# A change to a kernel

A Trainium2 kernel in raw Bass. Each change is traced through the code before it is run; then its result is given, and at the end why.

## The inputs

From the reference program:

~~~python
D_MODEL = 1024
BATCH = 1
SEQ = 256
DEPTH = 1
PLE_DIM = 256
HEAD_DIM = 64
A_Q_HEADS = 8
A_KV_HEADS = 2
A_GROUP = A_Q_HEADS // A_KV_HEADS
A_WINDOW = 128
B_HEADS = 8
B_PATTERNS = ((128, 1), (512, 4), (2048, 16))
N_HEADS_TOTAL = A_Q_HEADS + B_HEADS
A_Q = A_Q_HEADS * HEAD_DIM
A_KV = A_KV_HEADS * HEAD_DIM
B_W = B_HEADS * HEAD_DIM
D_IN = A_Q + 2 * A_KV + 3 * B_W
D_MIX = A_Q + B_W
D_FF = 2816
NUM_BUCKETS = 32
MAX_DISTANCE = 2048
BLOCK = 128
EPS = 1e-6
NEG_INF = -1e30
DEPTH_2 = 2
CTX_LEN = 256
GRID_W = 64
N_HEADS = 8
N_KV_HEADS = 2
KV_GROUP = N_HEADS // N_KV_HEADS
HEAD_DIM_2 = 128
ATTN_WIDTH = N_HEADS * HEAD_DIM_2
KV_WIDTH = N_KV_HEADS * HEAD_DIM_2
ROPE_AXIS_DIM = HEAD_DIM_2 // 2
ROPE_THETA = 10000.0
Q_BLOCK = 128
HYENA_WIDTH = D_MODEL // 2
HYENA_PROJ = 3 * HYENA_WIDTH
SHORT_CONV = 3
FILTER_EMB = 33
FILTER_BANDS = (FILTER_EMB - 1) // 2
FILTER_HIDDEN = 64
FILTER_OUT_GAIN = 0.05
DECAY_TARGET = 1e-2
FAST_DECAY_PCT = 0.3
SLOW_DECAY_PCT = 1.5
def setup_inputs(seed=0):
    out = dict(first_inputs(seed))
    for name, value in second_inputs(seed + 1).items():
        if name != "x":
            out[name + "_2"] = value
    return out
def setup_inputs(seed=0):
    import zlib
    import numpy as np
    out = dict(_drawn_inputs(seed))
    spreads = {}
    factors = {'sinks': 8.0,
     'ffn2_post_g': 3.675,
     'ple_pre_g': 4.846,
     'ctx_2': 3.844,
     'b_mod_2': 4.042,
     'q_norm_2': 8.0,
     'k_norm_2': 8.0,
     'conv_b_2': 8.0,
     'filt_freq_2': 3.848}
    for name, (base, spread) in spreads.items():
        noise = np.random.default_rng([zlib.crc32(name.encode()), seed]).standard_normal(out[name].shape)
        drawn = base * np.exp(spread * noise) if base else spread * noise
        out[name] = jnp.asarray(drawn.astype(out[name].dtype))
    for name, factor in factors.items():
        out[name] = (out[name] * factor).astype(out[name].dtype)
    return out
~~~

## The kernel

This version passes the check below. Parts that the changes do not touch are left out, as marked.

~~~python
from contextlib import ExitStack
import numpy as np
import concourse.bass as bass
from concourse import mybir
F32 = mybir.dt.float32
F32R = mybir.dt.float32r
ALU = mybir.AluOpType
ACT = mybir.ActivationFunctionType
AX = mybir.AxisListType
P = 128
D = 1024
KT = D // P
TX = 256
TB = 2 * TX
# ... lines 15 to 18 left out
RING = 3
AHEAD = 2
# ... lines 21 to 24 left out
HW = 512
HT = HW // P
FH = 64
FE = 33
CTILES = TB // P
MAGIC = 12582912.0
TWO_PI_HI = 6.28125
TWO_PI_LO = 2.0 * np.pi - 6.28125
PI_IN = 3.1415925
# ... lines 34 to 39 left out
def shape_tables():
# ... lines 41 to 56 left out
    row = np.repeat(np.arange(TX // 64, dtype=np.float32), 64)
# ... lines 58 to 67 left out
    lin = np.linspace(0.0, 1.0, TX, dtype=np.float32)[:, None]
# ... lines 69 to 87 left out
def param_rows():
# ... lines 89 to 96 left out
    at, used = {}, []
    for g, names in enumerate(tiles):
        row = 0
# ... lines 100 to 104 left out
PAR_AT, PAR_USED = param_rows()
# ... lines 106 to 110 left out
FIRST, TOTAL = {}, 0
for _name, _n in STAGES:
    FIRST[_name] = TOTAL
# ... lines 114 to 116 left out
MODC = 24
MODS = 2 * MODC
# ... lines 119 to 128 left out
def lin(i, step, const):
    return const if i is None else i * step + const
def steps(eng, stage, body, tail=0):
# ... lines 132 to 138 stand in the diff
    if turns:
        with eng.Fori(0, turns) as i:
            for u in range(3):
                body(i, head + u, c0 + head + u)
    for j in range(n - tail, n):
        body(None, j, c0 + j)
def two_blocks_kernel(nc, d):
    with ExitStack() as ctx:
        sems = {}
        def S(name):
            if name not in sems:
                sems[name] = ctx.enter_context(nc.semaphore(name))
            return sems[name]
        K = 1024
# ... lines 153 to 155 left out
        def at(name, shape, off, dt=F32):
            assert off + 4 * int(np.prod(shape[1:])) <= slab, name
            return nc.alloc_sbuf_tensor_at(name, shape, dt, offset=base + off)
# ... lines 159 to 170 left out
        DFT = at("DFT", [P, 2, 2, TB], 120 * K)
        IDFT = at("IDFT", [P, CTILES, TX], 128 * K)
        KR = at("KR", [P, 2, 2, TX], 132 * K)
        KIZ = at("KIZ", [P, 2, 2, TX], 136 * K)
        KRX = at("KRX", [P, 2, TX], 140 * K)
        ROT = at("ROT", [P, P], 142 * K)
        HHI, HLO = at("HHI", [P, HT, TB], 120 * K, F32R), at("HLO", [P, HT, TB], 132 * K, F32R)
        A = 144 * K
# ... lines 179 to 184 left out
        SQ1, SQ2 = at("SQ1", [P, KT, TX], A), at("SQ2", [P, KT, TB], A)
# ... lines 186 to 189 left out
        KS = at("KS", [P, TX], A + 23 * K)
        SB1 = [at(f"SB1{i}", [P, 4, TX], A + (24 + 6 * i) * K) for i in range(2)]
        SB0 = [at(f"SB0{i}", [P, 4, P], A + (28 + 6 * i) * K) for i in range(2)]
        PT1 = [at(f"PT1{i}", [P, 4, 3 * P], A + (36 + 6 * i) * K) for i in range(2)]
        QKV = at("QKV", [P, 12, TB], A)
        VT2 = at("VT2", [P, 8, P], A + 24 * K)
        HSQ = at("HSQ", [P, 2, TB], 192 * K)
        PB = at("PB", [P, 2, 2, TB], A + 32 * K)
        PT2 = at("PT2", [P, 2, 4, TX], A + 40 * K)
        BR = at("BR", [P, 2, TX], 196 * K)
# ... lines 200 to 207 stand in the diff
        YS = at("YS", [P, 2, CTILES, TX], A + 32 * K)
        VTT = at("VTT", [P, 2, HW], 124 * K)
        A2HI, A2LO = at("A2HI", [P, KT, TB], A + 16 * K, F32R), at("A2LO", [P, KT, TB], A + 32 * K, F32R)
        MG = at("MG", [P, KT, TB], A)
        YF, OUTS = at("YF", [P, KT, TX], A + 16 * K), at("OUTS", [P, 2, D], A + 24 * K)
# ... lines 213 to 218 left out
        PAR = at("PAR", [P, 4, P], 202 * K)
# ... lines 220 to 233 left out
        PS = ctx.enter_context(nc.psum_tensor("PS", [P, 8, 512], F32))
        bias_rows = nc.dram_tensor("bias_rows", (16, 384), F32).ap()
        def par(name, first=0, n=1):
            g, row, rows = PAR_AT[name]
            return PAR[:, g, row + first:row + first + n]
# ... lines 239 to 242 left out
        def ring1(j):
            return PS[:, 4 + j % 3, :].rearrange("p (t n) -> p t n", t=2)
# ... lines 245 to 251 stand in the diff
        def acc(m, n):
            return PS[:, m, :] if n == TB else PS[:, m // 2, m % 2 * TX:m % 2 * TX + TX]
        def acc_ready(eng, stage, inst, m, n):
# ... lines 255 to 261 stand in the diff
            return PS[:, STAT_BANK[n_norm], 0:P * t]
        def load_rows(eng, name):
            g, row, rows = PAR_AT[name]
            src = d[name]
            dims = " ".join("abc"[:len(src.shape)])
            flat = src.rearrange(f"{dims} -> ({dims})") if len(src.shape) > 1 else src
            width = FH if g == 3 else P
            eng.dma_start(GS[row:row + rows, g, 0:width], flat.rearrange("(r n) -> r n", n=width)).then_inc(S(f"in_par{g}"), 16)
        block = ctx.enter_context(nc.Block())
        @block.sync
        def _(sp):
            def load(i, c, src, dst, half=lambda ap, t: ap[:, t * (ap.shape[1] // 2):(t + 1) * (ap.shape[1] // 2), :]):
                if c >= RING:
                    sp.wait_ge(S("lo_done"), lin(i, 3, c - RING + 1))
                for t in range(2):
                    sp.dma_start(half(dst(RAW[:, c % RING, :]), t), half(src, t)).then_inc(S(f"raw{c % RING}"), 16)
            def cols(w, n_first, k=KT, width=2 * P):
                return w.rearrange("(k p) n -> p k n", p=P)[:, :, bass.ds(n_first, width)]
            def by_k(k):
                return lambda r: r.rearrange("p (k n) -> p k n", k=k)
            def mod_load(t):
                if mod_slot(t) >= 5 and mod_turns(t) == 1:
                    sp.wait_ge(S("pe_done"), FIRST["b1_out"])
# ... lines 285 to 292 left out
                src = d["w_mod_2"][layer][P * k:P * k + P, 2048 * r:2048 * r + 2048]
                sp.dma_start(MRAW[mod_slot(t)][:, :, :], src.rearrange("p (b n) -> p b n", b=4)).then_inc(S(f"mod_raw{mod_slot(t)}"), 16)
            def gate_up(stage, w, layer=None):
                view = w.rearrange("(k p) (t n) -> p k t n", p=P, t=2)
                def body(i, j, c):
                    if c == 1:
                        sp.wait_ge(S("in_par0"), 16 * sum(at[0] == 0 for at in PAR_AT.values()))
                    load(i, c, view[:, :, :, bass.ds(lin(i, 3 * P, j * P), P)],
                         lambda r: r.rearrange("p (k t n) -> p k t n", k=KT, t=2), lambda ap, t: ap[:, :, t, :])
                    if layer == 0 and i is None and j == 1:
                        sp.dma_start(PST[:, :, :], d["p"][0, 0].rearrange("(t p) n -> p t n", p=P)).then_inc(S("in_p"), 16)
                        sp.dma_start(CS[:, :, :], d["ctx_2"][0].rearrange("(t p) n -> p t n", p=P)).then_inc(S("in_ctx"), 16)
                    if layer == 0 and j >= 6:
                        if j < 9:
                            mod_load(j - 6)
                        elif j >= 11:
                            mod_load(j - 8)
                    if layer == 1 and j == 0:
                        for t in range(31, 36):
                            mod_load(t)
                    if layer == 1 and 7 <= j < 19:
                        mod_load(j + 29)
                if layer is None:
                    steps(sp, stage, body)
                else:
                    for j in range(FT):
                        body(None, j, FIRST[stage] + j)
            def down(stage, w):
                view = w.rearrange("(k p) n -> p k n", p=P)
                def body(i, j, c):
# ... lines 323 to 344 stand in the diff
            down("ffn1_dn", d["ffn1_w_down"][0])
            plain("b1_in", d["w_in"][0])
# ... lines 347 to 352 left out
            down("ffn2_dn", d["ffn2_w_down"][0])
            load(None, FIRST["ple_proj"], d["w_ple_proj"][0].rearrange("(k p) n -> p k n", p=P), by_k(2))
# ... lines 355 to 383 left out
        def _(pool):
# ... lines 385 to 405 left out
            for b in range(2):
                src = bass.AP(tensor=bias_rows.tensor, offset=8 * b * 384, ap=[[1, P], [384, 8], [1, TX]])
                pool.dma_start(BIAS[b][:, :, :], src).then_inc(S("bias_in"), 16)
            def x_update(u):
                for k in range(KT):
                    pool.wait_ge(S("xt"), KT * u + k + 1)
                    pool.tensor_tensor(X[:, k, 0:TX], X[:, k, 0:TX], TU[:, k, :], ALU.add).then_inc(S("xu"), 1)
# ... lines 413 to 427 left out
            x_update(2)
            add_squares(3, 6)
# ... lines 430 to 436 stand in the diff
                        .then_inc(S("h_cos"), 1)
                if layer == 0:
                    ctx_over_rms(1)
        @block.scalar
        def _(act):
            def split_w(i, c):
                if c >= TOTAL:
                    return
                act.wait_ge(S(f"raw{c % RING}"), lin(i, 32, 32 * (c // RING + 1)))
                if c >= RING:
                    act.wait_ge(S("pe_done"), lin(i, 3, c - RING + 1))
                act.activation(WHI[:, c % RING, :], RAW[:, c % RING, :], ACT.Copy).then_inc(S("hi_done"), 1)
            def split_h(i, inst, stage, j, hb, shi, n):
                act.wait_ge(S("h"), lin(i, 6, FT * inst + 2 * j + 2))
                if j >= RING:
                    act.wait_ge(S("pe_done"), lin(i, 3, FIRST[stage] + j - RING + 1))
                act.activation(shi[:, j % RING, :, 0:n], hb[:, bass.ds(lin(i, 6, 2 * j), 2), 0:n], ACT.Copy)\
                   .then_inc(S("hs_hi"), 1)
            def first_hidden(inst, hb, shi, n):
                for j in range(AHEAD):
                    split_h(None, inst, None, j, hb, shi, n)
# ... lines 458 to 463 stand in the diff
                    if i is not None or j + AHEAD < FT // 2:
# ... lines 465 to 470 stand in the diff
                act.activation(RT[:, 0:P * t], stat_row(n_norm, t), ACT.Sqrt, scale=1.0 / D, bias=EPSC[:, 0:1])\
                   .then_inc(S("n_std"), 1)
            def squares(src, dst, ready, ks=range(KT)):
                for k in ks:
                    ready(k)
                    act.activation(dst(k), src(k), ACT.Square).then_inc(S("n_sq"), 1)
            def gained(name, ready):
# ... lines 478 to 480 left out
                for k in range(0, KT, 4):
                    act.activation(SQ1[:, k:k + 4, :], X[:, k:k + 4, 0:TX], ACT.Square).then_inc(S("n_sq"), 4)
            def silus1(stage, inst, pre):
                def body(i, j, c):
                    if i is None and j == FT - 1:
                        first_hidden(inst, HB1, SHI1, TX)
                    split_w(i, c + AHEAD)
                    if i is None and j == 0:
                        norm_std(pre, 2)
                    act.wait_ge(S("gu"), lin(i, 3, FT * inst + j + 1))
                    act.activation(GU[:, j % RING, 0, :], GU[:, j % RING, 0, :], ACT.Silu).then_inc(S("sil"), 1)
                    if inst == 0 and i is None and j == 0:
                        act.wait_ge(S("p_ev"), 1)
                        act.activation(PHI[:, :, :], P32[:, :, :], ACT.Copy).then_inc(S("p_hi"), 1)
# ... lines 495 to 510 left out
            for inst, (pre, post) in enumerate(((0, 1), (4, 5))):
# ... lines 512 to 532 left out
                for g in range(4):
                    s = g % 2
                    act.wait_ge(S("a_nm"), g + 1)
                    for b in range(8):
                        src = SB1[s][:, b, :] if b < 4 else SB0[s][:, b - 4, :]
# ... lines 538 to 549 left out
                act.wait_ge(S("mod_used"), 31)
                for part in range(2):
                    for j in (range(3), range(3, 4))[part]:
                        split_w(None, FIRST["b1_out"] + j + AHEAD)
                    squares(lambda k: FB[:, k, :], lambda k: SQ1[:, k, :], lambda k: act.wait_ge(S("f_ev"), k // 2 + 1),
# ... lines 555 to 576 stand in the diff
            def modulated(n_norm, inst, which, shift, t, ready, squared=0):
                n = P * t
                squares(lambda k: X[:, k, 0:n], lambda k: SQ2[:, k, 0:n], ready, range(squared, KT))
                if t == 4:
                    act.wait_ge(S("n_ss"), n_norm + 1)
                    for g, sem in ((0, "n_stdx"), (TX, "n_std")):
                        act.activation(RT[:, g:g + TX], stat_row(n_norm, t)[:, g:g + TX], ACT.Sqrt, scale=1.0 / D,
                                       bias=EPSC[:, 0:1]).then_inc(S(sem), 1)
                else:
                    norm_std(n_norm, t)
# ... lines 587 to 600 left out
            def ctx_hi(inst, k):
                act.wait_ge(S("xmc"), KT * inst + k + 1)
                act.activation(AHI2[:, k, TX:TB], SQ2[:, k, TX:TB], ACT.Copy).then_inc(S("ctx_hi"), 1)
            for layer in range(2):
# ... lines 605 to 610 left out
                for q in range(6):
                    n = TB if layer == 0 or q >= 4 else TX
                    c = FIRST[f"qkv{layer}"] + q
# ... lines 614 to 628 stand in the diff
                    act.wait_ge(S("h_ss"), 5 * layer + pair + 1)
# ... lines 630 to 632 left out
                for q in range(6):
# ... lines 634 to 639 left out
                    split_w(None, c + AHEAD)
                    act.wait_ge(S("pe_done"), c + 1)
                    for t in range(2):
                        m = 2 * q + t
# ... lines 644 to 651 stand in the diff
                        act.wait_ge(S("h_ss"), 5 * layer + 1)
# ... lines 653 to 658 left out
                for grp in range(nt // TX):
# ... lines 660 to 663 left out
                    act.activation(VTT[:, :, :], PS[:, 0:2, :], ACT.Copy).then_inc(S("y_vt"), 1)
                units = [(0, h) for h in range(NH2)] + ([(1, h) for h in range(NH2)] if layer == 0 else [])
                u0 = 2 * NH2 * layer
                def exps(u):
# ... lines 668 to 670 left out
                    for t in range(2):
                        src = PS[:, 2 * s + t, :] if grp == 0 else PS[:, 2 * s, TX * t:TX * t + TX]
# ... lines 673 to 696 left out
                for j in range(2):
# ... lines 698 to 701 left out
                    src = PS[:, 4 * j:4 * j + 4, 0:nt]
# ... lines 703 to 747 left out
        def _(dve):
            def split_w(i, c):
                if c >= TOTAL:
                    return
                dve.wait_ge(S("hi_done"), lin(i, 3, c + 1))
                dve.tensor_tensor(WLO[:, c % RING, :], RAW[:, c % RING, :], WHI[:, c % RING, :].bitcast(F32), ALU.subtract)\
                   .then_inc(S("lo_done"), 1)
# ... lines 755 to 758 left out
            def first_hidden(inst, hb, shi, slo, n):
                for j in range(AHEAD):
                    split_h(None, inst, j, hb, shi, slo, n)
            def mod_columns():
                g, row, _ = PAR_AT["b_mod_2"]
                rows = PS[:, 5, :].rearrange("p (c b x) -> p b c x", c=4, b=4)
                dve.wait_ge(S("mod_tr"), 1)
                for layer in range(2):
                    bias = PAR[:, g, row + 48 * layer:row + 48 * layer + 48].rearrange("p (r b c) -> p r b c", r=3, b=4)
                    mods = MOD[:, layer, :, :].rearrange("p (r b c) v -> p r b c v", r=3, b=4)
                    for r in range(3):
# ... lines 770 to 780 stand in the diff
            def norm_row(n_norm, t):
                dve.wait_ge(S("n_std"), n_norm + 1)
# ... lines 783 to 790 left out
            def branch(src, gain, inst=None, name=None):
                for k in range(KT):
                    dve.scalar_tensor_tensor(out=TU[:, k, :], in0=src(k), scalar=gain(k), in1=RT[:, 0:TX],
                                             op0=ALU.mult, op1=ALU.mult).then_inc(S("xt"), 1)
# ... lines 795 to 830 left out
            for inst, (pre, post) in enumerate(((0, 1), (4, 5))):
# ... lines 832 to 853 left out
                if inst == 1:
                    dve.wait_ge(S("mod_ev"), 12)
                    for layer, w in ((0, 0), (0, 1), (1, 0), (1, 1)):
                        first, name = ((8, "norm_mix_2"), (32, "norm_ffn_2"))[w]
# ... lines 858 to 865 left out
                def z_tiles(i, j, c):
# ... lines 867 to 873 left out
                    g, row, _ = PAR_AT["b_in"]
# ... lines 875 to 941 left out
                for j in range(4):
                    c = FIRST["b1_out"] + j
                    split_w(None, c + AHEAD)
                    dve.wait_ge(S("pe_done"), c + 1)
                    dve.tensor_tensor(FB[:, 2 * j:2 * j + 2, :], ring1(j), over_tokens(par("b_out", 2 * j, 2), TX), ALU.add)\
                       .then_inc(S("f_ev"), 1)
                norm_row(3, 2)
                dve.wait_ge(S("f_ev"), 4)
                branch(lambda k: FB[:, k, :], lambda k: par("attn_post_g", k), 3, "ffn2_pre_g")
            split_w(None, FIRST["ple_proj"] + AHEAD)
            def embedded(j):
                dve.wait_ge(S("pg_sig"), j + 1)
                dve.tensor_tensor(FB[:, 2 * j:2 * j + 2, :], PG[:, 2 * j:2 * j + 2, :], projected(j), ALU.mult).then_inc(S("f_ev"), 1)
# ... lines 955 to 964 stand in the diff
                dve.tensor_tensor(GU[:, j % RING, :, :], ringp(j), over_tiles(RT[:, 0:TX], 2), ALU.mult).then_inc(S("pg"), 1)
# ... lines 966 to 969 left out
            dve.wait_ge(S("f_ev"), 8)
            branch(lambda k: FB[:, k, :], lambda k: par("ple_post_g", k))
            split_w(None, FIRST["ple_gate"] + 3 + AHEAD)
            def modulated(n_norm, inst, a_inst, which, shift, t):
# ... lines 974 to 985 left out
                for k in range(KT):
                    dve.scalar_tensor_tensor(out=SQ2[:, k, 0:TX], in0=X[:, k, 0:TX], scalar=GM[:, layer, which, k, 0:1],
                                             in1=RT[:, 0:TX], op0=ALU.mult, op1=ALU.mult).then_inc(S("xm"), 1)
                    if k == 6 and halves == 2:
                        dve.wait_ge(S("n_std"), n_norm + 1)
# ... lines 991 to 1001 left out
                       .then_inc(S("ctx_lo"), 1)
# ... lines 1003 to 1037 stand in the diff
                    dve.wait_ge(S("h_std"), 2 * layer + 1)
                    for kv in range(2):
# ... lines 1040 to 1054 left out
                for q in range(6):
# ... lines 1056 to 1061 left out
                    for t in range(2):
# ... lines 1063 to 1066 left out
                        dve.scalar_tensor_tensor(out=y3[:, :, 1:TX], in0=u3[:, :, 0:TX - 1], scalar=par("conv_w_2", 36 * layer + m),
                                                 in1=y3[:, :, 1:TX], op0=ALU.mult, op1=ALU.add).then_inc(S("hy_taps"), 1)
                        dve.wait_ge(S("hy_taps"), 24 * layer + 2 * m + 1)
                        dve.scalar_tensor_tensor(out=y3[:, :, 0:TX - 1], in0=u3[:, :, 1:TX],
                                                 scalar=par("conv_w_2", 36 * layer + 24 + m), in1=y3[:, :, 0:TX - 1],
                                                 op0=ALU.mult, op1=ALU.add).then_inc(S("hy_taps"), 1)
                        if m >= 8:
# ... lines 1074 to 1081 stand in the diff
                rotated(4, 6)
                tq = nt // P
# ... lines 1084 to 1088 left out
                def maxima(u):
# ... lines 1090 to 1092 left out
                    src = PS[:, 2 * s:2 * s + 2, :] if grp == 0 else PS[:, 2 * s, :].rearrange("p (t n) -> p t n", t=2)
                    dve.tensor_reduce(NM[:, s, 2:4], src, AX.X, ALU.max, negate=True).then_inc(S("b_nm"), 1)
# ... lines 1095 to 1241 left out
        def _(pe):
# ... lines 1243 to 1251 left out
            def by_columns(i, c, outs, hi, lo, n, k_tiles=KT, width=2 * P, ready=None, between=None):
                chunk_ready(i, c)
                if ready:
# ... lines 1255 to 1260 left out
                    last.then_inc(S("pe_done"), 1)
# ... lines 1262 to 1267 left out
                last.then_inc(S("pe_done"), 1)
            def by_halves(c, outs, hi, lo, x_lo, ctx_lo):
                chunk_ready(None, c)
                for half, (sem, before) in enumerate((x_lo, ctx_lo)):
                    g = slice(TX * half, TX * half + TX)
                    for k in range(KT):
                        pe.wait_ge(S(sem), before + k + 1)
                        for t, out in enumerate(outs):
# ... lines 1276 to 1281 stand in the diff
                def body(i, j, c):
                    chunk_ready(i, c)
                    pe.wait_ge(S("hs_lo"), lin(i, 3, FT // 2 * inst + j + 1))
                    end = i is None and j == FT // 2 - 1
                    for m in range(KT):
                        for kk in range(2):
                            start = i is None and j == 0 and kk == 0 and (n == TB or m % 2 == 0)
                            last = product(acc(m, n), *weights(c, m, kk, D), shi[:, j % RING, kk, 0:n],
# ... lines 1290 to 1302 stand in the diff
                for q in range(4):
                    last = pe.transpose(PS[:, 5, q * P:q * P + P], MROW[:, q * P:q * P + P], IDENT[:, :])
                last.then_inc(S("mod_tr"), 1)
            def modulation(*ts):
                for t in ts:
# ... lines 1308 to 1313 left out
                    last.then_inc(S("mod_used"), 1)
            def n_stat(n_norm):
                return 4 if n_norm in (8, 9, 10) else 2
            def norm_sums(n_norm, t, src, ks=range(KT)):
                for k in ks:
                    pe.wait_ge(S("n_sq"), KT * n_norm + k + 1)
                    last = pe.matmul(stat_row(n_norm, t), ONES[:, :], src[:, k, 0:P * t], start=k == 0, stop=k == KT - 1)
                    if k == KT - 1:
                        last.then_inc(S("n_ss"), 1)
            def norm_sum_added(count, n_norm):
                pe.wait_ge(S("n_pre"), 3 * count + 3)
                pe.matmul(stat_row(n_norm, 2), ONES[:, :], SQ1[:, 0, :], start=True, stop=True).then_inc(S("n_ss"), 1)
# ... lines 1326 to 1364 left out
            for inst, (pre, post) in enumerate(((0, 1), (4, 5))):
                f = f"ffn{inst + 1}"
                def gate_up(i, j, c):
                    first = i is None and j == 0
# ... lines 1369 to 1475 left out
                for j in range(4):
                    if j >= RING:
                        pe.wait_ge(S("f_ev"), j - RING + 1)
                    out = ring1(j)
                    by_columns(None, FIRST["b1_out"] + j, [out[:, 0, :], out[:, 1, :]], AHI1, ALO1, TX,
                               ready=wait_k("act_lo", 2 * KT) if j == 0 else None,
                               between=(lambda last: norm_sums(3, 2, SQ1, range(4))) if j == 3 else None)
                modulation(31)
                norm_sums(3, 2, SQ1, range(4, KT))
                modulation(32, 33, 34, 35)
# ... lines 1486 to 1491 stand in the diff
                if m == 6:
                    pe.wait_ge(S("n_std"), 6)
# ... lines 1494 to 1535 stand in the diff
                                last = pe.matmul(PS[:, 6 + ct % 2, :], DFT[:, r, t, ct * P:ct * P + P], HF[:, t, r, :],
# ... lines 1537 to 1544 stand in the diff
                        pe.wait_ge(S("qkv_ev"), 6 * layer + q - RING + 1)
                    out = ring2(q, n)
# ... lines 1547 to 1549 left out
                    else:
                        if q == 4 and layer == 1:
# ... lines 1552 to 1558 stand in the diff
                    pe.wait_ge(S("f_fix"), 2 * layer + 2)
                    for kv in range(2):
# ... lines 1561 to 1578 left out
                for q in range(6):
                    if q < RING:
                        pe.wait_ge(S("qkv_ev"), 6 * layer + q + RING + 1)
                    else:
# ... lines 1583 to 1589 stand in the diff
                    elif q >= 3:
# ... lines 1591 to 1761 left out
~~~

## The check

Each version is built for the chip and then run in the instruction-level simulator with its race detector on. The run must end, and the outputs must be finite and agree with the reference within bounds. A version can fail by a data race, a semaphore race, a deadlock, NaN or inf, wrong values, a read of memory that it has not written, or a refusal by the build. The simulator fills memory that was never written with NaN and refuses most reads of bytes that still belong to an earlier tile.

## Change 1, to the kernel above

~~~diff
--- before.py
+++ after.py
@@ -132,7 +132,7 @@
     n, c0 = CHUNKS[stage], FIRST[stage]
     head = 3 + (n - 3 - tail) % 3
     turns = (n - head - tail) // 3
-    if turns < 2:
+    if turns < 2 or stage == "ffn2_dn":
         head, turns, tail = n, 0, 0
     for j in range(head):
         body(None, j, c0 + j)
@@ -200,8 +200,8 @@
         ROPE = at("ROPE", [P, 2, TX], 198 * K)
         FW4, DEC = at("FW4", [FH, 2 * HW], A + 36 * K), at("DEC", [P, 2, HW], A + 32 * K)
         HF = at("HF", [P, 2, 2, HW], A + 40 * K)
-        ZF = at("ZF", [FE, TX], 192 * K)
-        FW = [at(f"FW{i}", [FE if i == 0 else FH, FH], 193 * K + 256 * i) for i in range(3)]
+        ZF = [at("ZF0", [FE, TX], A + 31 * K), at("ZF1", [FE, TX], 192 * K)]
+        FW = [[at(f"FW{l}{i}", [FE if i == 0 else FH, FH], off + 256 * i) for i in range(3)] for l, off in enumerate((129 * K, 193 * K))]
         FU = at("FU", [FH, 4, TX], A + 24 * K)
         HA = at("HA", [FH, 3, TX], A + 28 * K)
         HY = at("HY", [P, 12, TB], A + 24 * K)
@@ -245,7 +245,7 @@
         def projected(b):
             return PS[:, (5, 6, 7, 4)[b], :].rearrange("p (t n) -> p t n", t=2)
         def ringp(j):
-            return PS[:, j % 3, :].rearrange("p (t n) -> p t n", t=2)
+            return PS[:, j % 2, :].rearrange("p (t n) -> p t n", t=2)
         def ring2(j, n):
             s = 2 * (j % 3)
             return PS[:, s:s + 2, :] if n == TB else PS[:, s, :].rearrange("p (t n) -> p t n", t=2)
@@ -255,7 +255,7 @@
             banks = KT if n == TB else KT // 2
             b = m if n == TB else m // 2
             if b < banks - 1:
-                eng.wait_ge(S(f"acc{inst}"), b + 1)
+                eng.wait_ge(S("acc"), (0, 3, 6, 13)[inst] + b + 1)
             else:
                 eng.wait_ge(S("pe_done"), FIRST[stage] + FT // 2)
         def stat_row(n_norm, t):
@@ -323,22 +323,38 @@
                     load(i, c, view[:, bass.ds(lin(i, 6, 2 * j), 2), :], by_k(2))
                     if stage == "ffn1_dn" and i is None and j < 3:
                         mod_load(14 + j)
+                    if stage == "ffn2_dn" and j == 0:
+                        filter_tables(0)
                 steps(sp, stage, body, tail=2)
             def plain(stage, w, first=0):
-                steps(sp, stage, lambda i, j, c: load(i, c, cols(w, lin(i, 6 * P, first + 2 * P * j)), by_k(KT)))
+                def body(i, j, c):
+                    load(i, c, cols(w, lin(i, 6 * P, first + 2 * P * j)), by_k(KT))
+                    if stage == "ple_gate" and j == 2:
+                        dft_table(0)
+                steps(sp, stage, body)
+            def filter_tables(layer):
+                if layer == 0:
+                    sp.wait_ge(S("mod_used"), MODS)
+                for dst, src in ((FW[layer][0][:, :], d["filt_w1_2"][layer]), (ZF[layer][:, :], d["zfeat"]),
+                                 (FW[layer][1][:, :], d["filt_w2_2"][layer]), (FW[layer][2][:, :], d["filt_w3_2"][layer]),
+                                 (FW4[:, :], d["filt_w4_2"][layer]), (DEC[:, :, :], d["decay"].rearrange("(t p) n -> p t n", p=P))):
+                    sp.dma_start(dst, src).then_inc(S("filter"), 16)
+            def dft_table(layer):
+                if layer == 0:
+                    sp.wait_ge(S("pe_done"), FIRST["ple_proj"])
+                sp.dma_start(DFT[:, :, :, :], d["dft"].rearrange("r (t p) n -> p r t n", p=P)).then_inc(S("dft"), 16)
             def tables(layer):
                 if layer == 0:
                     sp.wait_ge(S("xu"), 4 * KT)
                 else:
                     sp.wait_ge(S("xd"), 2 * KT)
                 sp.wait_ge(S("pe_done"), FIRST[f"qkv{layer}"])
-                for dst, src in ((FW[0][:, :], d["filt_w1_2"][layer]), (ZF[:, :], d["zfeat"]),
-                                 (FW[1][:, :], d["filt_w2_2"][layer]), (FW[2][:, :], d["filt_w3_2"][layer]),
-                                 (FW4[:, :], d["filt_w4_2"][layer]), (DEC[:, :, :], d["decay"].rearrange("(t p) n -> p t n", p=P)),
-                                 (DFT[:, :, :, :], d["dft"].rearrange("r (t p) n -> p r t n", p=P)),
-                                 (IDFT[:, :, :], d["idft"].rearrange("(t p) n -> p t n", p=P)),
+                if layer == 1:
+                    filter_tables(1)
+                    dft_table(1)
+                for dst, src in ((IDFT[:, :, :], d["idft"].rearrange("(t p) n -> p t n", p=P)),
                                  (ROPE[:, :, :], d["rope"]), (ROT[:, :], d["rot"])):
-                    sp.dma_start(dst, src).then_inc(S(f"tables{layer}"), 16)
+                    sp.dma_start(dst, src).then_inc(S("tables"), 16)
             sp.dma_start(IDENT[:, :], d["ident"]).then_inc(S("in_ident"), 16)
             sp.dma_start(XS[:, :, :], d["x"][0].rearrange("(t p) n -> p t n", p=P)).then_inc(S("in_x"), 16)
             gate_up("ffn1_gu", d["ffn1_w_gu"][0], 0)
@@ -430,7 +446,7 @@
             x_update(3)
             for layer in range(2):
                 ctx_over_rms(2 * layer)
-                pool.wait_ge(S(f"tables{layer}"), 160)
+                pool.wait_ge(S("tables"), 48 * (layer + 1))
                 for r, j in enumerate((8, 0, 2, 4, 6)):
                     pool.wait_ge(S("h_rot"), 5 * layer + r + 1)
                     pool.tensor_tensor(QKV[:, j:j + 2, 0:TX], QKV[:, j:j + 2, 0:TX], over_tiles(ROPE[:, 0, :], 2), ALU.mult)\
@@ -458,6 +474,9 @@
             def mod_rows():
                 act.wait_ge(S("mod_used"), MODS)
                 act.activation(MROW[:, :], PS[:, 7, :], ACT.Copy).then_inc(S("mod_row"), 1)
+            def filter_sine(layer, l):
+                act.wait_ge(S("f_arg"), 6 * (3 * layer + l + 1))
+                act.activation(HA[:, l, :], FU[:, 1, :], ACT.Sin).then_inc(S("f_h"), 1)
             def down(stage, inst, hb, shi, n):
                 def body(i, j, c):
                     split_w(i, c + AHEAD)
@@ -465,6 +484,8 @@
                         split_h(i, inst, stage, j + AHEAD, hb, shi, n)
                     if inst == 1 and i is None and j == 0:
                         mod_rows()
+                    if inst == 1 and j in (4, 6, 8):
+                        filter_sine(0, j // 2 - 2)
                 steps(act, stage, body, tail=2)
             def norm_std(n_norm, t):
                 act.wait_ge(S("n_ss"), n_norm + 1)
@@ -555,22 +576,34 @@
                             range(4 * part, 4 * part + 4))
                 norm_std(3, 2)
                 gained("ffn2_pre_g", lambda k: act.wait_ge(S("xu"), KT + k + 1))
+            split_w(None, FIRST["ple_proj"] + AHEAD)
             gained("ple_pre_g", lambda k: act.wait_ge(S("xu"), 2 * KT + k + 1))
-            split_w(None, FIRST["ple_proj"] + AHEAD)
+            def spectrum_out(ct):
+                act.wait_ge(S("s_ct"), ct + 1)
+                src = PS[:, 7 if ct == 3 else 2, :].rearrange("p (h n) -> p h n", h=2)
+                act.activation((KR if ct < 2 else KIZ)[:, :, ct % 2, :], src, ACT.Copy).then_inc(S("s_ev"), 1)
+                if ct == 0:
+                    act.activation(KRX[:, :, :], src, ACT.Copy).then_inc(S("s_ev"), 1)
             def embedded_squares(j):
                 act.wait_ge(S("f_ev"), 4 + j + 1)
                 act.activation(SQ1[:, 2 * j:2 * j + 2, :], FB[:, 2 * j:2 * j + 2, :], ACT.Square).then_inc(S("n_sq"), 2)
             for j in range(4):
-                if j < 3:
+                if j == 0:
+                    split_w(None, FIRST["ple_gate"] + AHEAD)
+                    split_w(None, FIRST["ple_gate"] + 1 + AHEAD)
+                    spectrum_out(0)
+                    norm_std(6, 2)
+                if j == 2:
                     split_w(None, FIRST["ple_gate"] + j + AHEAD)
-                if j == 0:
-                    norm_std(6, 2)
                 act.wait_ge(S("pg"), j + 1)
                 act.activation(PG[:, 2 * j:2 * j + 2, :], GU[:, j % RING, :, :], ACT.Sigmoid).then_inc(S("pg_sig"), 1)
-                if j:
+                if j == 0:
+                    spectrum_out(1)
+                else:
                     embedded_squares(j - 1)
             embedded_squares(3)
             norm_std(7, 2)
+            spectrum_out(2)
             split_w(None, FIRST["ple_gate"] + 3 + AHEAD)
             def mod_tile(first, k, v):
                 return MOD[:, layer, first + k, v:v + 1]
@@ -614,15 +647,17 @@
                     split_w(None, c + AHEAD)
                     act.wait_ge(S("pe_done"), c + 1)
                     act.activation(QKV[:, 2 * q:2 * q + 2, 0:n], ring2(q, n), ACT.Copy).then_inc(S("qkv_ev"), 1)
-                    if q < 3:
-                        act.wait_ge(S("f_arg"), 6 * (3 * layer + q + 1))
-                        act.activation(HA[:, q, :], FU[:, 1, :], ACT.Sin).then_inc(S("f_h"), 1)
+                    if layer == 0 and q == 0:
+                        spectrum_out(3)
+                    if layer == 1 and q < 3:
+                        filter_sine(1, q)
                     if q in (1, 2) and layer == 1:
                         ctx_modulated(2, 0, 0, range(4 * q - 4, 4 * q))
-                act.wait_ge(S("f_k"), 2 * layer + 1)
-                for h in range(2):
-                    act.activation(KR[:, h, :, :], PS[:, 6:8, TX * h:TX * h + TX], ACT.Copy).then_inc(S("f_kc"), 1)
-                act.activation(KRX[:, :, :], PS[:, 6, :].rearrange("p (h n) -> p h n", h=2), ACT.Copy).then_inc(S("f_kc"), 1)
+                if layer == 1:
+                    act.wait_ge(S("f_k"), 1)
+                    for h in range(2):
+                        act.activation(KR[:, h, :, :], PS[:, 6:8, TX * h:TX * h + TX], ACT.Copy).then_inc(S("f_kc"), 1)
+                    act.activation(KRX[:, :, :], PS[:, 6, :].rearrange("p (h n) -> p h n", h=2), ACT.Copy).then_inc(S("f_kc"), 1)
                 def query_pair(pair):
                     if pair == 0:
                         act.wait_ge(S("h_kn"), 2 * layer + 2)
@@ -644,8 +679,8 @@
                         act.activation(HY[:, m, 0:nt], ring2(q, nt)[:, t, :], ACT.Identity,
                                        scale=par("conv_w_2", 36 * layer + 12 + m), bias=par("conv_b_2", 12 * layer + m))\
                            .then_inc(S("hy_mid"), 1)
-                    if q == 0:
-                        act.wait_ge(S("f_k"), 2 * layer + 2)
+                    if q == 0 and layer == 1:
+                        act.wait_ge(S("f_k"), 2)
                         for h in range(2):
                             act.activation(KIZ[:, h, :, :], PS[:, 6:8, TX * h:TX * h + TX], ACT.Copy).then_inc(S("f_kc"), 1)
                     if q == 1:
@@ -770,11 +805,39 @@
                         for v in range(2):
                             dve.tensor_tensor(mods[:, r, :, :, v], rows[:, :, :, 6 * layer + 2 * r + v], bias[:, r, :, :], ALU.add)\
                                .then_inc(S("mod_ev"), 1)
+            def network(layer, l):
+                a0 = 6 * (3 * layer + l)
+                dve.wait_ge(S("f_mm"), 3 * layer + l + 1)
+                row = PAR_AT[f"filt_b{l + 1}_2"][1] + layer
+                fr = PAR_AT["filt_freq_2"][1] + 3 * layer + l
+                dve.tensor_scalar(FU[:, 0, :], PS[0:FH, 7, 0:TX], PAR[0:FH, 3, row:row + 1], PAR[0:FH, 3, fr:fr + 1],
+                                  ALU.add, ALU.mult).then_inc(S("f_arg"), 1)
+                dve.wait_ge(S("f_arg"), a0 + 1)
+                dve.tensor_scalar(FU[:, 1, :], FU[:, 0, :], 1.0 / (2.0 * np.pi), MAGIC, ALU.mult, ALU.add)\
+                   .then_inc(S("f_arg"), 1)
+                dve.wait_ge(S("f_arg"), a0 + 2)
+                dve.tensor_scalar(FU[:, 2, :], FU[:, 1, :], -MAGIC, None, ALU.add).then_inc(S("f_arg"), 1)
+                dve.wait_ge(S("f_arg"), a0 + 3)
+                dve.scalar_tensor_tensor(out=FU[:, 3, :], in0=FU[:, 2, :], scalar=-TWO_PI_HI, in1=FU[:, 0, :],
+                                         op0=ALU.mult, op1=ALU.add).then_inc(S("f_arg"), 1)
+                dve.wait_ge(S("f_arg"), a0 + 4)
+                dve.scalar_tensor_tensor(out=FU[:, 0, :], in0=FU[:, 2, :], scalar=-TWO_PI_LO, in1=FU[:, 3, :],
+                                         op0=ALU.mult, op1=ALU.add).then_inc(S("f_arg"), 1)
+                dve.wait_ge(S("f_arg"), a0 + 5)
+                dve.tensor_scalar(FU[:, 1, :], FU[:, 0, :], PI_IN, -PI_IN, ALU.min, ALU.max).then_inc(S("f_arg"), 1)
+            def decay(layer, t):
+                dve.wait_ge(S("f_taps"), 2 * layer + t + 1)
+                for r in range(2):
+                    dve.tensor_tensor(HF[:, t, r, :], PS[:, 6 + r, :], DEC[:, t, :], ALU.mult).then_inc(S("f_dec"), 1)
             def down(stage, inst, hb, shi, slo, n):
                 def body(i, j, c):
                     split_w(i, c + AHEAD)
                     if i is not None or j + AHEAD < FT // 2:
                         split_h(i, inst, j + AHEAD, hb, shi, slo, n)
+                    if inst == 1 and j in (3, 5, 7):
+                        network(0, j // 2 - 1)
+                    if inst == 1 and j >= 9:
+                        decay(0, j - 9)
                     if inst == 1 and i is None and j == 2:
                         mod_columns()
                 steps(dve, stage, body, tail=2)
@@ -955,10 +1018,12 @@
             dve.wait_ge(S("pe_done"), FIRST["ple_proj"] + 1)
             for j in range(4):
                 c = FIRST["ple_gate"] + j
-                if j < 3:
+                if j == 0:
                     split_w(None, c + AHEAD)
-                if j == 0:
+                    split_w(None, c + 1 + AHEAD)
                     norm_row(6, 2)
+                if j == 2:
+                    split_w(None, c + AHEAD)
                 dve.wait_ge(S("pe_done"), c + 1)
                 if j >= RING:
                     dve.wait_ge(S("pg_sig"), j - RING + 1)
@@ -1003,35 +1068,12 @@
             for layer in range(2):
                 nt = TB if layer == 0 else TX
                 modulated(8 + 2 * layer, 2 * layer, 5 + 2 * layer, 0, 0, 4)
-                def network(l):
-                    a0 = 6 * (3 * layer + l)
-                    dve.wait_ge(S("f_mm"), 3 * layer + l + 1)
-                    row = PAR_AT[f"filt_b{l + 1}_2"][1] + layer
-                    fr = PAR_AT["filt_freq_2"][1] + 3 * layer + l
-                    dve.tensor_scalar(FU[:, 0, :], PS[0:FH, 7, 0:TX], PAR[0:FH, 3, row:row + 1], PAR[0:FH, 3, fr:fr + 1],
-                                      ALU.add, ALU.mult).then_inc(S("f_arg"), 1)
-                    dve.wait_ge(S("f_arg"), a0 + 1)
-                    dve.tensor_scalar(FU[:, 1, :], FU[:, 0, :], 1.0 / (2.0 * np.pi), MAGIC, ALU.mult, ALU.add)\
-                       .then_inc(S("f_arg"), 1)
-                    dve.wait_ge(S("f_arg"), a0 + 2)
-                    dve.tensor_scalar(FU[:, 2, :], FU[:, 1, :], -MAGIC, None, ALU.add).then_inc(S("f_arg"), 1)
-                    dve.wait_ge(S("f_arg"), a0 + 3)
-                    dve.scalar_tensor_tensor(out=FU[:, 3, :], in0=FU[:, 2, :], scalar=-TWO_PI_HI, in1=FU[:, 0, :],
-                                             op0=ALU.mult, op1=ALU.add).then_inc(S("f_arg"), 1)
-                    dve.wait_ge(S("f_arg"), a0 + 4)
-                    dve.scalar_tensor_tensor(out=FU[:, 0, :], in0=FU[:, 2, :], scalar=-TWO_PI_LO, in1=FU[:, 3, :],
-                                             op0=ALU.mult, op1=ALU.add).then_inc(S("f_arg"), 1)
-                    dve.wait_ge(S("f_arg"), a0 + 5)
-                    dve.tensor_scalar(FU[:, 1, :], FU[:, 0, :], PI_IN, -PI_IN, ALU.min, ALU.max).then_inc(S("f_arg"), 1)
-                def decay(t):
-                    dve.wait_ge(S("f_taps"), 2 * layer + t + 1)
-                    for r in range(2):
-                        dve.tensor_tensor(HF[:, t, r, :], PS[:, 6 + r, :], DEC[:, t, :], ALU.mult).then_inc(S("f_dec"), 1)
-                beside = [lambda: network(0), lambda: network(1), lambda: network(2), lambda: decay(0), lambda: decay(1),
-                          lambda: None]
                 for q in range(6):
                     split_w(None, FIRST[f"qkv{layer}"] + q + AHEAD)
-                    beside[q]()
+                    if layer == 1 and q < 3:
+                        network(1, q)
+                    elif layer == 1 and q < 5:
+                        decay(1, q - 3)
                     if q in (1, 2) and layer == 1:
                         ctx_low(2, range(4 * q - 4, 4 * q))
                 def keys():
@@ -1074,8 +1116,13 @@
                             dve.wait_ge(S("hy_taps"), 24 * layer + 2 * m + 2)
                             dve.tensor_tensor(HY[:, m, 0:nt], HY[:, m, 0:nt], HY[:, m - 4, 0:nt], ALU.mult).then_inc(S("hy_v"), 1)
                     if q == 0:
-                        dve.wait_ge(S("f_kc"), 5 * layer + 5)
-                        dve.tensor_copy(KRX[0:1, :, :], PS[0:1, 6, :].rearrange("p (h n) -> p h n", h=2)).then_inc(S("f_fix"), 1)
+                        if layer == 0:
+                            dve.wait_ge(S("s_ev"), 5)
+                            dve.tensor_copy(KRX[0:1, :, :], KIZ[0:1, :, 0, :]).then_inc(S("f_fix"), 1)
+                            dve.wait_ge(S("f_fix"), 1)
+                        else:
+                            dve.wait_ge(S("f_kc"), 5)
+                            dve.tensor_copy(KRX[0:1, :, :], PS[0:1, 6, :].rearrange("p (h n) -> p h n", h=2)).then_inc(S("f_fix"), 1)
                         dve.memset(KIZ[0:1, :, 0, :], 0.0).then_inc(S("f_fix"), 1)
                 rotated(2, 2)
                 rotated(3, 4)
@@ -1276,6 +1323,24 @@
                             last = product(out[:, g], *weights(c, t, k, 2 * P), hi[:, k, g], lo[:, k, g],
                                            half == 0 and k == 0, k == KT - 1, shared=True)
                 last.then_inc(S("pe_done"), 1)
+            def network(layer, l):
+                if l == 0:
+                    pe.wait_ge(S("filter"), 96 * (layer + 1))
+                else:
+                    pe.wait_ge(S("f_h"), 3 * layer + l)
+                pe.matmul(PS[0:FH, 7, 0:TX], FW[layer][l][:, :], ZF[layer][:, :] if l == 0 else HA[:, l - 1, :], start=True, stop=True)\
+                  .then_inc(S("f_mm"), 1)
+            def taps(layer, t):
+                if t == 0:
+                    pe.wait_ge(S("f_h"), 3 * layer + 3)
+                    if layer == 1:
+                        pe.wait_ge(S("n_std"), 11)
+                else:
+                    pe.wait_ge(S("f_dec"), 4 * layer + 2)
+                for r in range(2):
+                    last = pe.matmul(PS[:, 6 + r, :], HA[:, 2, t * P:t * P + P], FW4[:, r * HW:r * HW + HW],
+                                     start=True, stop=True)
+                last.then_inc(S("f_taps"), 1)
             def down(stage, inst, shi, slo, n, n_norm, squared):
                 lag = 2 if n == TB else 1
                 per_bank = 1 if n == TB else 2
@@ -1290,13 +1355,17 @@
                                            slo[:, j % RING, kk, 0:n], start, end and kk == 1, shared=True)
                         if end and (m + 1) % per_bank == 0:
                             b = m // per_bank
-                            last.then_inc(S(f"acc{inst}" if m < KT - 1 else "pe_done"), 1)
+                            last.then_inc(S("acc" if m < KT - 1 else "pe_done"), 1)
                             if b >= lag:
                                 norm_sums(n_norm, n_stat(n_norm), squared, range(per_bank * (b - lag), per_bank * (b - lag + 1)))
                     if not end:
                         last.then_inc(S("pe_done"), 1)
                     if inst == 1 and i is None and j == 1:
                         mod_turn()
+                    if inst == 1 and j in (2, 4, 6):
+                        network(0, j // 2 - 1)
+                    if inst == 1 and j in (8, 9):
+                        taps(0, j - 8)
                 steps(pe, stage, body, tail=2)
             def mod_turn():
                 pe.wait_ge(S("mod_row"), 1)
@@ -1486,6 +1555,7 @@
             pe.wait_ge(S("p_lo"), 1)
             pe.wait_ge(S("gu"), 2 * FT)
             pe.wait_ge(S("mod_ev"), 12)
+            pe.wait_ge(S("f_dec"), 4)
             c = FIRST["ple_proj"]
             chunk_ready(None, c)
             for m in range(KT):
@@ -1494,42 +1564,48 @@
                 for k in range(2):
                     last = product(projected(m // 2)[:, m % 2, :], *weights(c, m, k, D), PHI[:, k, :], PLO[:, k, :], k == 0, k == 1)
             last.then_inc(S("pe_done"), 1)
+            def spectrum_tile(ct, parts):
+                if ct == 0 and 0 in parts:
+                    pe.wait_ge(S("dft"), 16)
+                    pe.wait_ge(S("f_dec"), 4)
+                    pe.wait_ge(S("xt"), 2 * KT + 6)
+                elif ct < 3 and 0 in parts:
+                    pe.wait_ge(S("s_ev"), ct + 1)
+                elif 0 in parts:
+                    pe.wait_ge(S("f_ev"), 7)
+                for a in parts:
+                    r, t = a // 2, a % 2
+                    last = pe.matmul(PS[:, 7 if ct == 3 else 2, :], DFT[:, r, t, ct * P:ct * P + P], HF[:, t, r, :],
+                                     start=a == 0, stop=a == 3)
+                if 3 in parts:
+                    last.then_inc(S("s_ct"), 1)
             for j in range(4):
-                if j < RING:
+                if j < 2:
                     pe.wait_ge(S("xt"), 2 * KT + 2 * j + 2)
                 else:
-                    pe.wait_ge(S("pg"), j - RING + 1)
+                    pe.wait_ge(S("pg"), j - 1)
                 out = ringp(j)
                 by_columns(None, FIRST["ple_gate"] + j, [out[:, 0, :], out[:, 1, :]], AHI1, ALO1, TX,
                            ready=wait_k("act_lo", 4 * KT) if j == 0 else None,
                            between=(lambda last: norm_sums(7, 2, SQ1, range(2))) if j == 3 else None)
+                if j == 0:
+                    spectrum_tile(0, range(4))
                 if j == 1:
                     norm_sum_added(3, 6)
-            norm_sums(7, 2, SQ1, range(2, KT))
+                    spectrum_tile(1, range(4))
+            norm_sums(7, 2, SQ1, range(2, 6))
+            spectrum_tile(2, range(2))
+            norm_sums(7, 2, SQ1, range(6, KT))
+            spectrum_tile(2, range(2, 4))
+            spectrum_tile(3, range(1))
             for layer in range(2):
                 nt = TB if layer == 0 else TX
-                def network(l):
-                    if l == 0:
-                        pe.wait_ge(S(f"tables{layer}"), 160)
-                    else:
-                        pe.wait_ge(S("f_h"), 3 * layer + l)
-                    pe.matmul(PS[0:FH, 7, 0:TX], FW[l][:, :], ZF[:, :] if l == 0 else HA[:, l - 1, :], start=True, stop=True)\
-                      .then_inc(S("f_mm"), 1)
-                def taps(t):
-                    if t == 0:
-                        pe.wait_ge(S("f_h"), 3 * layer + 3)
-                        pe.wait_ge(S("n_std"), 9 + 2 * layer)
-                    else:
-                        pe.wait_ge(S("f_dec"), 4 * layer + 2)
-                    for r in range(2):
-                        last = pe.matmul(PS[:, 6 + r, :], HA[:, 2, t * P:t * P + P], FW4[:, r * HW:r * HW + HW],
-                                         start=True, stop=True)
-                    last.then_inc(S("f_taps"), 1)
                 def spectrum(half):
                     if half == 0:
-                        pe.wait_ge(S("f_dec"), 4 * layer + 4)
+                        pe.wait_ge(S("dft"), 32)
+                        pe.wait_ge(S("f_dec"), 8)
                     else:
-                        pe.wait_ge(S("f_kc"), 5 * layer + 3)
+                        pe.wait_ge(S("f_kc"), 3)
                     for ct in (2 * half, 2 * half + 1):
                         for r in range(2):
                             for t in range(2):
@@ -1537,8 +1613,10 @@
                                                  start=r + t == 0, stop=r + t == 2)
                     last.then_inc(S("f_k"), 1)
                 norm_sums(8 + 2 * layer, 4, SQ2, range((0, 6)[layer], KT))
-                beside = [lambda: network(0), lambda: network(1), lambda: network(2), lambda: taps(0), lambda: taps(1),
-                          lambda: spectrum(0)]
+                if layer == 0:
+                    spectrum_tile(3, range(1, 4))
+                beside = [lambda: network(1, 0), lambda: network(1, 1), lambda: network(1, 2), lambda: taps(1, 0),
+                          lambda: taps(1, 1), lambda: spectrum(0)]
                 for q in range(6):
                     n = TB if layer == 0 or q >= 4 else TX
                     if q >= RING:
@@ -1552,7 +1630,8 @@
                             pe.wait_ge(S("ctx_lo"), 3 * KT)
                         by_columns(None, FIRST[f"qkv{layer}"] + q, outs, AHI2, ALO2, n,
                                    ready=wait_k("act_lo", KT * (5 + 2 * layer)) if q == 0 else None)
-                    beside[q]()
+                    if layer == 1:
+                        beside[q]()
                 tq = nt // P
                 def key_sums():
                     pe.wait_ge(S("h_sq"), 5 * layer + 1)
@@ -1583,7 +1662,7 @@
                         pe.wait_ge(S("hy_taps"), 24 * layer + 4 * (q - RING + 1))
                     out = ring2(q, nt)
                     by_columns(None, FIRST[f"hy{layer}"] + q, [out[:, 0, :], out[:, 1, :]], AHI2, ALO2, nt)
-                    if q == 0:
+                    if q == 0 and layer == 1:
                         spectrum(1)
                     elif q == 1:
                         key_sums()
~~~

### Trace

1. Hunks in order.
 - `steps`: `ffn2_dn` is fully unrolled.
 - Layout: ZF0 at A+31K, FW0x at 129K, ZF1 at 192K, FW1x at 193K.
 - `ringp` rotates over 2 banks instead of 3.
 - `acc_ready`: `acc{inst}` becomes one semaphore `acc` with offsets (0,3,6,13).
 - SP: `filter_tables(0)` moves into ffn2_dn j=0, and `dft_table(0)` into ple_gate j=2. `tables` shrinks to 3 transfers per layer.
 - Pool waits on `tables` at 48 per layer.
 - ACT: `filter_sine` at j=4,6,8, `spectrum_out`, and a new split order.
 - DVE: `network` and `decay` move into down, with a new split order in ple_gate and a KRX fix for layer 0.
 - PE: `network` and `taps` in down, plus `spectrum_tile` over ple_gate and qkv0.

2. `steps`. FT = 2816/128 = 22, so ffn2_dn has FT//2 = 11 chunks. With tail=2, head was 3+(11-3-2)%3 = 3 and turns was 2. Now head=11, tail=0, so j runs 0..10 with i None. Does `end = i is None and j == FT // 2 - 1` still hold at j=10? Yes. The ACT condition `i is not None or j + AHEAD < FT // 2` splits for j up to 8, giving hidden chunks up to 10. `start` needs j==0 only. All bodies are concrete, so `j in (4, 6, 8)` is meaningful.

3. `acc`. Stages with n=TX have 4 banks and increment for m=1,3,5, which is 3; m=7 goes to `pe_done`. Those with n=TB have 8 banks and 7 increments. Offsets 0,3,6,13 match instances 0,1 (TX), 2 (TB) and 3. Only PE increments `acc`, in matmul order, and PE matmuls complete in program order. A wait at 6+b+1 needs all of instance 2's first b+1. The count is consistent.

4. Bytes of the new tables. A = 144K. ZF0 occupies 175K..176K (256 floats). SB1/SB0 start at A+24K = 168K; SB1[1] is 174..178K and PT1 starts at 180K, all block 1 attention. FW4 is 180..184K (1024 floats = 4K), DEC is 176..180K, HF is 184..192K, FU is 168..172K and HA is 172..175K. ZF0 thus sits exactly between HA and DEC. FW00..02 occupy 129K..129.75K, inside DFT (120..128K)? DFT is 2·2·512·4 = 8K, ending at 128K, so FW0 lies in IDFT (128..132K), which `tables(0)` loads much later.

5. Who else owns 168..192K during ffn2_dn? SQ1 is A..A+8K. The MRAW, HB1, GU, TU, P32 and FB addresses are left out. `filter_tables(0)` waits `mod_used` at MODS = 48, so every modulation matmul has read its MRAW slot; that is the evident owner of these bytes. Block 1 attention precedes modulation turns 31-35 on PE, and DVE's block 1 writes precede b1_out. CS and PST lie at unseen addresses. Is the SP wait itself cyclic? mod tiles 36..47 are issued in ffn2_gu at 7<=j<19, before ffn2_dn j=0 on SP, and `mod_rows` on ACT already waited on the same value at ffn2_dn j=0. PE consumes them before ffn2_dn j=1's `mod_turn`. SP stalls at j=0 until those are done, with chunk 0 already loaded. PE's modulation turns must not need chunk 1; they lie in gate_up (left out), and `mod_row` is waited on at j==1. Closed on the printed lines.

6. `filter` counts. Six transfers of 16 give 96 per layer, and PE waits 96*(layer+1). Could layer 1's DMAs satisfy layer 0's wait? `filter_tables(1)` is issued after `xd` 2*KT and `pe_done` FIRST["qkv1"], both long after PE passed the wait at 96. Closed. `dft`: 16 then 32, same ordering. `tables`: 48 per layer, Pool waits 48 and 96; layer 1's transfers follow `xd`. Any other user of `tables{layer}`, such as PE for ROT and IDFT, previously relied on the network wait of 160. Now PE's reads of ROT must be ordered by something else. ROT is read in rotations after `h_rot`-like steps in left-out lines. That is the removed wait to trace.

7. Readers of the three remaining tables are ROPE (Pool and possibly DVE), ROT (PE) and IDFT (PE). Before, PE's `network(0)` waited `tables0` at 160 on its own queue, which covered ROT and IDFT on PE. After, PE waits only `filter` and `dft`. Pool waits `tables` 48 before multiplying QKV by ROPE[:,0]. `pool.wait_ge(S("h_rot"), 5*layer+r+1)` shows Pool's in-place multiply follows a rotation, since it overwrites QKV that PE read; `h_rot` is raised by PE (the rotation product) or by DVE after it. The rotation matmul reading ROT then precedes Pool's work on that pair, so Pool's wait cannot order PE's first ROT read. The left-out lines 1561-1578 after `f_fix` and `for kv` are unchanged by the diff, so an explicit `tables` wait there could only be under the old name `tables0`, which no longer gets increments; an unchanged left-out line with that name would hang.

8. Can another chain give PE the ROT data? SP issues ROT after `xu` 4*KT and `pe_done` FIRST["qkv0"], inside qkv loading. SP issue order is not completion order; HWDGE completion is not FIFO. Pool passes `tables` before its first rotary product, and the add in DVE's `rotated` follows Pool. A chain through Pool into PE before the first rotation needs a Pool product that PE waits on earlier. `ctx_over_rms(0)` precedes the Pool wait. Could Pool's h_cos for r=0 come first? It needs `h_rot` 1. What raises `h_rot` sits in left-out lines; it may be PE's rotation matmul.

9. The reading most consistent with the names is that `h_rot` comes from the PE rotation and `h_cos` from Pool's cosine product. DVE multiplies the rotated PSUM by ROPE[:,1] and adds in `rotated`, the add after `h_cos`. PE's ROT read for r=0 in layer 0 has no printed wait on `tables`. For layer 1, ROT is rewritten. The KRX fix matters too: PE waits `f_fix` 2*layer+2, DVE-only.

10. PSUM for spectra. Bank 2 is freed by `ringp` using banks 0,1. `n_stat(6)` and `n_stat(7)` are both 2 and STAT_BANK is left out; `projected` uses 5,6,7,4. `spectrum_tile(0)` writes bank 2 after waiting `xt` 2*KT+6. ct 3 writes bank 7 after `f_ev` 7, so FB tiles from projected b=2 (bank 7) are read. ACT reads of ct 0 twice: `s_ev` 1 and 2; ct 1 waits `s_ev` 2, ct 2 waits 3, and ACT's total is 5, matching DVE's 5. `spectrum_out(0)` on ACT precedes `norm_std(6)`, whose sums follow tile 0 on PE. No cycle there.

11. Ring depth in ple_gate. PE waits `pg` j-1: j=2 needs 1, j=3 needs 2, right for two banks. DVE splits chunk 0+2 and 1+2 at j=0; the second needs ACT's `hi_done`, which needs `pe_done` of ple_proj, issued earlier on PE. j=1 does none and j=2 one. Balanced on both engines. `dft_table(0)` at 120..128K waits `pe_done` FIRST["ple_proj"], the end of ffn2_dn; VTT at 124K and HHI are block 2 uses.

12. KIZ row for layer 0: `f_fix` 1 after `tensor_copy`, then memset, giving 2; layer 1 gives 4. `f_kc` totals 5 in layer 1. The network chain on DVE at j=3 waits `f_mm` 1 from PE j=2, which needs `split_h` done earlier on DVE; ACT's sine at j=4 follows. decay at j=9 follows taps at PE j=8, whose HA comes from ACT j=8 `filter_sine`, after DVE j=7. ACT at j=8 had already issued split_w and split_h. PE j=8 needs hidden chunk 8, split at j=6. No cycle. PS banks 6 and 7 in ffn2_dn: accumulators use banks 0..3, mod rows used 7 and 5. MROW's copy out of bank 7 precedes network(0) via `mod_row`.

13. Weighing. Filter, spectrum and accumulator counts all close. What stands out is the removed 160 wait on PE, which covered ROT before the first rotation; no printed line replaces it, and Pool's rotary product sits after `h_rot`. The riskiest forecast is an unordered DMA write of ROT against a PE read, reported by the race detector. The rotation and its wait lie in left-out lines, so certainty is limited.

Verdict before the run: it fails with a data race (chance of passing: 42 in 100).

### Result

The version passed the check. It also gave the right result on a Trainium2 chip.

## Why change 1 passed

A near version failed with a data race:

~~~text
PsumBankConflict: PSUM bank conflict (core 0): PE WRITE(PS) and the earlier DVE READ(PS) both use PSUM bank 6, partitions 0-31, and nothing orders them: the earlier instruction is DVE instruction #351 and engine PE is only synchronized with DVE instructions through #349.
Prior Instruction I-3695 : DVE TensorTensor wait:S[f_taps]>=2 out=[dt.float32@HF_114_set+1024:[[2048, 128], [1, 512]]] in=[dt.float32@PS_set+3072:[[4096, 128], [1, 512]], dt.float32@DEC_113_set+512:[[1024, 128], [1, 512]]] op=AluOpType.mult  update:S[f_dec]++1
[cut]
~~~

From that version to this one:

~~~diff
--- before.py
+++ after.py
@@ -1556,4 +1556,5 @@
             pe.wait_ge(S("gu"), 2 * FT)
             pe.wait_ge(S("mod_ev"), 12)
+            pe.wait_ge(S("f_dec"), 4)
             c = FIRST["ple_proj"]
             chunk_ready(None, c)
~~~

The tightest new spot is PSUM banks 6 and 7 at the end of `ffn2_dn`. `taps(0, t)` now writes `PS[:, 6 + r, :]` there, and DVE's `decay(0, t)` reads it back. The next PE stage, `ple_proj`, writes `projected(m // 2)`, whose banks are `(5, 6, 7, 4)`, so m = 2 and 3 land in bank 6.

Without the added line, PE's only wait on the decays before that write is `pe.wait_ge(S("f_dec"), 4 * layer + 2)` in `taps(0, 1)`, which covers `decay(0, 0)`. `chunk_ready` for `ple_proj` needs only the split issued on DVE at j = 9, before either decay.

The near version's message names this pair: PE's write to bank 6 and DVE #351, the multiply waiting `S[f_taps]>=2` and reading `PS_set+3072`, with PE synchronized only through #349 (likely the second multiply of `decay(0, 0)`).

`pe.wait_ge(S("f_dec"), 4)` before `ple_proj` covers both multiplies of `decay(0, 1)`. It makes no cycle: those need `f_taps` 2, which PE raised earlier. The wait in `spectrum_tile(0)` comes too late for `ple_proj`.

The deciding rule comes from the message and the Trainium skill's PSUM page: two engines touching one bank and quadrant must be ordered by semaphore.

The trace in hindsight. Steps 7 to 9 and 13 went wrong. "no printed line replaces it" was turned into a race on ROT, although what raises `h_rot` and PE's rotation waits are not printed; the detector found no such race in this version. The suspicion should have stayed open rather than decide the forecast. Step 7's possible hang on the old name `tables0` did not occur either.

The place that mattered was passed by. Step 10 listed `projected` on banks "5,6,7,4", and step 12 looked at banks 6 and 7 only against the accumulators and mod rows. Neither asked who last read them before `ple_proj`: `decay(0, 1)` at DVE's j = 10, closed by the hunk adding `pe.wait_ge(S("f_dec"), 4)`.

Step 11 is also inexact: ACT's split of chunk `FIRST["ple_gate"] + 1 + AHEAD` waits `pe_done` for the first `ple_gate` chunk, not merely `ple_proj`. No cycle follows, since that chunk's weights were split earlier.

To carry over. When work that uses PSUM banks moves into an earlier stage, list the next writer of each bank after its new place and find the wait that covers the last read by the other engine. A removed wait whose readers stand in unprinted lines is an open question, not a fault.
